# A change to a kernel

A Trainium2 kernel in raw Bass. Each change is traced through the code before it is run; then its result is given, and at the end why.

## The inputs

From the reference program:

~~~python
D_MODEL = 1024
BATCH = 1
SEQ = 512
DEPTH = 2
GRID_W = 64
CTX_LEN = 256
D_MIX = D_MODEL
HEAD_DIM = 64
POOL_GROUPS = 4
POOL_WINDOWS = (2, 4, 8, 16)
POOL_DIM = D_MIX // 4
POOL_GROUP_DIM = POOL_DIM // POOL_GROUPS
NA_HEADS = (D_MIX - POOL_DIM) // 2 // HEAD_DIM
NA_DIM = NA_HEADS * HEAD_DIM
NA_KH = 8
NA_KW = 16
RET_HEADS = (D_MIX - POOL_DIM - NA_DIM) // HEAD_DIM
RET_DIM = RET_HEADS * HEAD_DIM
RET_CHUNK = 128
D_FF = 2816
CONV_W = 3
ROPE_BASE = 10000.0
ROT_QUARTER = HEAD_DIM // 4
EPS = 1e-6
NEG_INF = -1e30
IN_SIZES = (POOL_DIM, NA_DIM, NA_DIM, NA_DIM, RET_DIM, RET_DIM, RET_DIM, RET_DIM)
IN_DIM = sum(IN_SIZES)
SPLIT_POINTS = tuple(int(s) for s in np.cumsum(IN_SIZES)[:-1])
DEPTH_2 = 1
MEM_TOKENS = 256
MLA_HEADS = 8
MLA_NOPE = 64
MLA_ROPE = 32
MLA_V = 64
MLA_Q_RANK = 256
MLA_KV_RANK = 128
Q_BLOCK = 128
HY_WIDTH = D_MODEL - MLA_HEADS * MLA_V
HY_ORDER = 2
HY_DIRS = 2
HY_BANDS = 16
HY_EMB = 1 + 2 * HY_BANDS
HY_FFN = 64
HY_TARGET = 1e-2
OFF_Q = 0
def setup_inputs(seed=0):
    out = dict(first_inputs(seed))
    for name, value in second_inputs(seed + 1).items():
        if name != "x":
            out[name + "_2"] = value
    return out
def setup_inputs(seed=0):
    import zlib
    import numpy as np
    out = dict(_drawn_inputs(seed))
    spreads = {}
    factors = {'norm1_g': 3.088,
     'na_rpb': 8.0,
     'ret_gn_g': 7.065,
     'norm2_g': 2.959,
     'conv_b': 2.903,
     'q_norm_g_2': 3.444,
     'hy_freq_2': 5.769,
     'attn_out_g_2': 3.779,
     'hy_out_g_2': 3.539,
     'cross_norm_g_2': 8.0,
     'mem_norm_g_2': 8.0,
     'ffn_norm_g_2': 2.827,
     'b_route_group_2': 23.953,
     'b_route_expert_2': 14.23,
     'final_norm_g_2': 7.795}
    for name, (base, spread) in spreads.items():
        noise = np.random.default_rng([zlib.crc32(name.encode()), seed]).standard_normal(out[name].shape)
        drawn = base * np.exp(spread * noise) if base else spread * noise
        out[name] = __import__('jax').numpy.asarray(drawn.astype(out[name].dtype))
    for name, factor in factors.items():
        out[name] = (out[name] * factor).astype(out[name].dtype)
    return out
~~~

## The kernel

This version passes the check below. Parts that the changes do not touch are left out, as marked.

~~~python
import contextlib
import dataclasses
import math
import numpy as np
import concourse.bass as bass
from concourse import mybir
from concourse.alu_op_type import AluOpType as ALU
F32 = mybir.dt.float32
F32R = mybir.dt.float32r
ACT = mybir.ActivationFunctionType
AX = mybir.AxisListType.X
P = 128
D = 1024
KT = D // P
S = 512
CTX = 256
# ... lines 17 to 28 left out
RING = 3
# ... lines 30 to 42 left out
CONVOLVED_AHEAD = 10
POOL, NAQ, NAK, RQ, RK, GATE, NAV, RV, NPX = 0, 2, 5, 8, 11, 14, 17, 20, 23
MIXED = (0, 1, 2, 3, 4, 8, 9, 10)
MQ, MKV, MKR, HY = 0, 2, 3, 4
# ... lines 47 to 86 left out
        self.at, self.n = {}, 0
    def add(self, name, count):
        self.at[name] = self.n
# ... lines 90 to 193 left out
    earlier = p < np.arange(P)[None, :]
# ... lines 195 to 215 left out
def lay_out(x):
# ... lines 217 to 224 left out
    both = np.concatenate([x[name][0].reshape(EXPERTS, KT, P, 256) for name in ("w_gate_2", "w_up_2")], axis=3)
# ... lines 226 to 234 left out
    route = np.concatenate([x["w_route_group_2"][0], x["w_route_expert_2"][0]], axis=1)
# ... lines 236 to 242 left out
        self.sem = nc.alloc_semaphore(name)
        self.base = self.n = 0
    def up(self, by=1):
        self.n += by
        return self.sem
    def at(self, k):
        return self.base + k
# ... lines 250 to 258 left out
    def __init__(self, need, weight, tiles, partitions, width, rows=None, first=0, onto=False, carry=False):
        self.need, self.weight, self.tiles, self.rows, self.onto, self.carry = need, weight, tiles, rows, onto, carry
        self.partitions, self.width, self.first = partitions, width, first
        self.pieces = [(a, b) for a, b in ((first, min(first + width, 512)), (512, first + width)) if a < b]
class Deferred:
# ... lines 264 to 267 left out
        self.squares, self.rstd = tiles_in(self.width, squares)[0:4], rstd[:, 0:self.width]
        self.rooms = rooms
        self.segments = [(0, S, CTX - self.first, 0)] + ([(S, T, 0, 1)] if need_ctx else [])
        self.area, self.offset = b.ps[:, 3072:4096], self.first
# ... lines 272 to 286 left out
    def square(self, act, k):
        squared, added = self.b.sig("squared"), self.b.sig("squares_added")
# ... lines 289 to 292 left out
    def add_squares(self, dve):
        squared, added = self.b.sig("squared"), self.b.sig("squares_added")
# ... lines 295 to 312 left out
    def mean(self, pe, area):
        added, summed = self.b.sig("squares_added"), self.b.sig("summed")
# ... lines 315 to 332 left out
        self.done, self.ready, self.sined = b.sig("features_done"), b.sig("reduced"), b.sig("sined")
# ... lines 334 to 361 left out
class PairNorm:
    offset = 0
    def __init__(self, b, rooms, totals, passing, rstd, first_rstd):
        self.b, self.rooms, self.totals, self.passing, self.rstd, self.first_rstd = b, rooms, totals, passing, rstd, first_rstd
# ... lines 366 to 374 left out
    def on_scalar(self, act):
        b = self.b
        squared, added, varied, rooted = b.sig("squared"), b.sig("squares_added"), b.sig("varied"), b.sig("rooted")
# ... lines 378 to 389 left out
            pe.wait_ge(b.sig("squares_added").sem, b.sig("squares_added").at(2 * KT - 2))
# ... lines 391 to 395 left out
    def on_vector(self, dve):
        b = self.b
        squared, added, varied, rooted, vstep = b.sig("squared"), b.sig("squares_added"), b.sig("varied"), b.sig("rooted"), b.sig("vector_step")
# ... lines 399 to 416 left out
        self.b, self.rooms, self.root = b, rooms, root
    def high(self, act, k):
        if k >= 4:
            act.wait_ge(self.b.sig("scaled").sem, self.b.sig("scaled").at(k - 3))
# ... lines 421 to 436 left out
class MemoryNorm:
    offset = 0
    def __init__(self, b, rooms, memory, squares, rstd, token_rstd):
        self.b, self.rooms, self.memory, self.squares, self.rstd, self.token_rstd = b, rooms, memory, squares, rstd, token_rstd
# ... lines 441 to 445 left out
    def high(self, act, k):
        value, gain = self.of(k)
        return act.activation(self.b.rounded(self.rooms[k][1]), value, ACT.Identity, scale=gain)
    def low(self, dve, k):
        (value, gain), (low, high) = self.of(k), self.rooms[k]
# ... lines 451 to 466 left out
        for root, area in ((self.rstd[0], self.areas[0]), (self.token_rstd, self.token_area), (self.rstd[1], self.areas[1])):
# ... lines 468 to 473 left out
def tiles_in(width, *areas):
    return [a[:, i * width:(i + 1) * width] for a in areas for i in range(a.shape[1] // width)]
# ... lines 476 to 480 left out
class ModulationProducts:
    def __init__(self, b, first, count, bank, partial, resident=None):
        self.b, self.first, self.count, self.partial, self.resident = b, first, count, partial, resident
# ... lines 484 to 487 left out
    def products(self, pe, n):
        b = self.b
        if self.resident:
            area, landed = self.resident[n]
            pe.wait_ge(landed, 16)
# ... lines 493 to 502 left out
        mm.then_inc(b.done.up(), 1)
# ... lines 504 to 508 left out
    def copy(self, act, n):
        act.wait_ge(self.b.done.sem, self.ends[n])
        if n >= 2:
            act.wait_ge(self.summed.sem, self.summed.at(n - 1))
        act.activation(self.partial[n % 2], self.partial_ps[n % len(self.partial_ps)], ACT.Copy).then_inc(self.copied.up(), 1)
# ... lines 514 to 519 left out
    def finish(self, dve):
        b, vstep = self.b, self.b.sig("vector_step")
        dve.wait_ge(self.summed.sem, self.summed.at(self.count))
        ps = self.sums_ps[:, 0:4 * self.count].rearrange("p (m s) -> p m s", s=2)
# ... lines 524 to 534 left out
class Builder:
    def __init__(self, nc, t, out):
# ... lines 537 to 539 left out
        def alloc(name, cols, twin=False):
            at = (nc.sbuf_base + 31) // 32 * 32
            area = nc.alloc_sbuf_tensor(name, [P, cols], F32)[:, :]
# ... lines 543 to 552 left out
        self.base = alloc("base", BASE_COLS)
        self.mods = alloc("mods", DEPTH * 2 * 48).rearrange("p (l s m) -> p l s m", l=DEPTH, s=2)
        self.gains = alloc("gains", DEPTH * 2 * 2 * KT).rearrange("p (l s n k) -> p l s n k", l=DEPTH, s=2, n=2)
        self.small = alloc("small", 128)
        self.work = alloc("work", 10872, twin=True)
        self.ps = nc.alloc_psum_tensor("ps", [P, 4096], F32)[:, :]
        self.ident = self.base[:, 0:P]
        self.ones = self.base[:, P:2 * P]
# ... lines 561 to 563 left out
        self.earlier = self.base[:, 3 * P + 10:4 * P + 10]
# ... lines 565 to 578 left out
        self.landed = [nc.alloc_semaphore(f"strip_landed_{i}") for i in range(RING)]
        self.done = self.sig("product_done")
        self.joined = None
    def sig(self, name):
        if name not in self.signals:
            self.signals[name] = Signal(self.nc, name)
        return self.signals[name]
# ... lines 586 to 595 left out
    def without_border(self):
        with self.nc.Block(no_gpsimd_drain=True) as block:
            self.joined = block
            yield
            self.joined = None
    def v(self, name, i=0, n=1):
        a = VEC[name] + i
# ... lines 603 to 608 stand in the diff
            if i >= RING:
                sp.wait_ge(self.done.sem, self.freed_at[i - RING])
            slot = i % RING
            sp.dma_start(self.ring[:, slot * STRIP:slot * STRIP + WIDTH[i]],
                         self.t["stream"][i, :, 0:WIDTH[i]]).then_inc(self.landed[slot], 16)
        self.issued = until
    def strip(self, pe, i):
        pe.wait_ge(self.landed[i % RING], 16 * (i // RING + 1))
        a = (i % RING) * STRIP
        return self.ring[:, a:a + WIDTH[i]]
    def rounded(self, area):
        return self.twins[area.tensor.name][:, area.offset:area.offset + area.shape[1]]
    def split_high(self, act, value, high):
        return act.activation(self.rounded(high), value, ACT.Copy)
    def high_of(self, n):
        return self.high[(n + self.turn) % 2][:, 0:WIDTH[n]]
    def split_ahead(self, count):
        views = []
        for n in range(len(self.freed_at), len(self.freed_at) + count):
# ... lines 628 to 650 left out
    def load(self, items):
        landed = self.sig("inputs_landed")
        with self.stage() as block:
            @block.scalar
            def _(act):
                for dst, src in items:
                    act.dma_start(dst, src).then_inc(landed.up(16), 16)
                act.wait_ge(landed.sem, landed.now())
        done, taken = self.done, self.sig("taken_by_vector")
    def project(self, units, strips, finish, sources, banks_each=1, prefetch=None, deferred=None, add=None, gpsimd=None,
                early=None, following_strip=False, loads=None, following_halves=False, after=None, beside=None, tiles_ahead=0):
        first = len(self.freed_at)
        done, taken = self.done, self.sig("taken_by_vector")
# ... lines 664 to 668 left out
        ends, evicted = [], []
# ... lines 670 to 698 left out
        with self.stage() as block:
            @block.tensor
            def _(pe):
                seen_strips, seen_tiles = 0, 0
                for i, u in enumerate(units):
# ... lines 704 to 711 left out
                    for j, tile in enumerate(u.tiles):
# ... lines 713 to 717 left out
                        if tile >= seen_tiles:
                            seen_tiles = tile + 1
                            if seen_tiles > tiles_ahead:
                                pe.wait_ge(tile_low.sem, tile_low.at(seen_tiles - tiles_ahead))
# ... lines 722 to 789 left out
    def attention(self, heads, nq, width, depth, q, k, v, outs, scale, tmp, modulation=None, prefetch=None, ahead=0, normed_pairs=None, paired=None,
# ... lines 791 to 793 left out
        exped, normed, turned = self.sig("exponentials"), self.sig("normalised"), self.sig("turned")
# ... lines 795 to 807 left out
        squared, summed = self.sig("squared"), self.sig("summed")
# ... lines 809 to 812 left out
        next_high = self.sig("next_high")
# ... lines 814 to 964 left out
    def start(self):
        landed, done = self.sig("inputs_landed"), self.sig("conditioned")
# ... lines 967 to 990 left out
        work = ModulationProducts(self, 0, MOD_FIRST, self.bank(0), tiles_in(256, self.work[:, 0:512]), self.first_modulation)
# ... lines 992 to 1012 left out
        rooms = list(zip(tiles_in(T + 2, w[:, 0:KT * (T + 2)]), tiles_in(T + 2, self.xn)))
# ... lines 1014 to 1045 left out
    def load_bias(self, queue, l, u):
        landed = self.sig(f"bias_landed_{u % 4}")
        queue.dma_start(self.bias_rooms[:, (u + 2) % 4, :, 0:256], self.t["bias"][12 * l + u].rearrange("p (e k) -> p e k", e=2)).then_inc(landed.up(16), 16)
    def windows(self, pool, n, areas, need_ctx):
# ... lines 1050 to 1058 left out
        for level in range(2 + 2 * n):
            dst = sums[level % 2]
            if level > 0:
                src, half = sums[(level + 1) % 2], 2 ** (level - 1)
# ... lines 1063 to 1071 left out
        for a, b, _ in runs:
            settle(pool, pool.tensor_tensor(px[:, n, a:b], padded[:, a:b], px[:, n, a:b], ALU.subtract), step)
    def neighbourhood(self, l, need_ctx):
# ... lines 1075 to 1091 left out
        exped, inverted, normed = self.sig("exponentials"), self.sig("sums_inverted"), self.sig("normalised")
        turned, copied, valued, stored = self.sig("turned"), self.sig("turned_copied"), self.sig("valued"), self.sig("stored")
# ... lines 1094 to 1103 left out
        projected, evicted, shifted = self.done, self.sig("taken_by_vector"), self.sig("tile_shifted")
# ... lines 1105 to 1325 left out
    def retention(self, l, need_ctx):
        px, vr = self.px, self.vr
        w = self.work
        at = [0]
# ... lines 1330 to 1340 left out
        at[0] = 1560
# ... lines 1342 to 1350 left out
        landed, vstep = self.sig("inputs_landed"), self.sig("vector_step")
        powered, masked, scored = self.sig("powered"), self.sig("masked"), self.sig("scored")
        turned, decayed, updated = self.sig("turned"), self.sig("keys_decayed"), self.sig("state_updates")
        carried, queried = self.sig("states_carried"), self.sig("queries_decayed")
        weighed, valued, stored = self.sig("weighed"), self.sig("valued"), self.sig("stored")
        squared, varied, logged, rooted, gated = self.sig("squared"), self.sig("varied"), self.sig("logged"), self.sig("rooted"), self.sig("gated")
# ... lines 1357 to 1368 left out
        with self.stage() as block:
# ... lines 1370 to 1451 left out
            def _(act):
# ... lines 1453 to 1461 left out
                for p in range(3):
                    for d, name in enumerate(("decay_pf", "decay_pb")):
                        act.activation(qtab[:, d, p, :], qramp[d], ACT.Exp, scale=self.v((name, l), p)).then_inc(powered.up(), 1)
                def square(p):
# ... lines 1466 to 1468 left out
                    act.activation(sq[p % 2][:, 0:qw], px[:, RQ + p, 0:qw], ACT.Square).then_inc(squared.up(), 1)
# ... lines 1470 to 1474 left out
                def root(p):
                    act.wait_ge(logged.sem, logged.at(p + 1))
                    act.activation(rstd[p % 2][:, 0:qw], rstd[p % 2][:, 0:qw], ACT.Exp, scale=-0.5).then_inc(rooted.up(), 1)
# ... lines 1478 to 1489 left out
            def _(pool):
                pool.wait_ge(powered.sem, powered.at(6))
                settle(pool, pool.tensor_tensor(mask, factors[0], factors[1], ALU.mult), masked)
                pool.tensor_tensor(mask, mask, diag.unsqueeze(1).to_broadcast([P, HEADS, P]), ALU.add).then_inc(masked.up(), 1)
# ... lines 1494 to 1504 left out
            def _(dve):
# ... lines 1506 to 1534 left out
                ready = [2, 2, 4, 6, 6]
                for n, step in enumerate(steps):
                    dve.wait_ge(updated.sem, updated.at(ready[n]))
# ... lines 1538 to 1554 left out
                def gate(p):
                    t = px[:, RQ + p, 0:qw]
                    dve.wait_ge(squared.sem, squared.at(p + 1))
# ... lines 1558 to 1567 left out
                weigh(2)
                gate(0)
                store(1)
                gate(1)
                normalise(0)
                store(2)
# ... lines 1574 to 1583 stand in the diff
            def after(dve, i):
                if 1 <= i <= LOWS_AHEAD:
                    dve.wait_ge(next_high.sem, next_high.at(i))
                    next_sources.low(dve, i - 1)
        def finish(eng, i, ps):
            for a, b, gate in segments:
                if gate is None:
                    ins = eng.tensor_tensor(residual(i)[:, a:b], ps[:, a:b], residual(i)[:, a:b], ALU.add)
                else:
                    ins = eng.scalar_tensor_tensor(out=residual(i)[:, a:b], in0=ps[:, a:b], scalar=gate(i), in1=residual(i)[:, a:b],
                                                   op0=ALU.mult, op1=ALU.add)
            return ins
        self.project(units, 4, finish, banks_each=2, prefetch=prefetch, add=add, gpsimd=gpsimd, after=after,
                     following_strip=bool(next_sources), following_halves=bool(next_sources), tiles_ahead=tiles_ahead,
                     sources=[(src(k)[:, 0:width], room) for k, room in zip(range(KT), rooms or tiles_in(width, self.work))])
# ... lines 1599 to 1605 left out
        rooms = list(zip(lows, tiles_in(width + 2, self.xn)))[0:KT]
        return Deferred(self, l, 1, need_ctx, self.work[:, 3088:6176], self.big[:, FT * width:FT * width + width], rooms)
    def ffn_up(self, l, need_ctx, deferred):
        width = T if need_ctx else S
        base = 0 if need_ctx else CTX
# ... lines 1611 to 1620 left out
        done, evicted, shifted, convolved = self.sig("product_done"), self.sig("scaled"), self.sig("shifted"), self.sig("convolved")
# ... lines 1622 to 1636 left out
        down_sources, tiles_ahead = self.down_sources(l, width)
        next_high = self.sig("next_high")
# ... lines 1639 to 1642 left out
        with self.stage() as block:
# ... lines 1644 to 1647 left out
            def _(pe):
                for i, c in halves_of:
# ... lines 1650 to 1653 left out
                    if i >= 2:
                        pe.wait_ge(evicted.sem, evicted.at(2 * (i - 2) + c + 1))
# ... lines 1656 to 1664 left out
                    mm.then_inc(done.up(), 1)
# ... lines 1666 to 1671 left out
            def _(act):
                def high(i, c):
                    self.strip(act, first + i)
                    act.wait_ge(done.sem, done.at(2 * (i - 1) + c + 1))
                    act.activation(high_w[c], half(i, c)[0], ACT.Copy).then_inc(strip_high.up(), 1)
                def shift(i, c):
                    act.wait_ge(evicted.sem, evicted.at(2 * i + c + 1))
# ... lines 1679 to 1688 left out
                for i, c in halves_of:
# ... lines 1690 to 1694 left out
                    if c == 1 and 0 <= i - 2 < tiles_ahead:
                        act.wait_ge(gated.sem, gated.at(len(runs) * (i - 1)))
                        self.split_high(act, *down_sources[i - 2]).then_inc(next_high.up(), 1)
# ... lines 1698 to 1760 left out
    def ffn_down(self, l, need_ctx):
        width = T if need_ctx else S
        g, segments = self.g, self.gates(l, 5, need_ctx)
# ... lines 1764 to 1771 left out
        sources, tiles_ahead = self.down_sources(l, width)
# ... lines 1773 to 1802 left out
        for dst, src in ((w[:, 10240:10240 + S + 5], self.t["hyena"]), (w[0:65, 6144:8192], self.t["filter"]), (w[:, 8192:10240], self.t["decay"]),
                         (w[:, 0:6144], self.t["dft"])):
            sp.dma_start(dst, src).then_inc(self.hyena_landed, 16)
    def hyena_filters(self):
# ... lines 1807 to 1812 left out
        norm, next_high = self.pair_norm, self.sig("next_high")
        h = self.features
        ex = [self.xn[:, 1536 + i * S:1536 + (i + 1) * S] for i in range(2)]
        done, vstep = self.sig("product_done"), self.sig("vector_step")
        exped, multiplied, combined = self.sig("exponentials"), self.sig("multiplied"), self.sig("combined")
# ... lines 1818 to 1908 left out
    def second_projection(self):
# ... lines 1910 to 1919 left out
        rooms = [self.xn[:, a:a + S] for a in (4096, 5120, 5632)]
# ... lines 1921 to 1928 left out
        def after(dve, i):
# ... lines 1930 to 1934 left out
    def convolve_centre(self, act, i, out):
        src, weight, bias = self.p2[:, HY + i, :], self.v("hy_cw", 12 + i), self.v("hy_cb", i)
        act.activation(out[:, 0:256], src[:, 0:256], ACT.Identity, scale=weight, bias=bias)
        return act.activation(out[:, 256:512], src[:, 256:512][:, ::-1], ACT.Identity, scale=weight, bias=bias)
    def convolve_sides(self, dve, i, c):
        src, before, after = self.p2[:, HY + i, :], self.v("hy_cw", i), self.v("hy_cw", 24 + i)
# ... lines 1941 to 1948 left out
        rooms = [(w[:, 6144 + k * S:6144 + (k + 1) * S], xn[:, k, :]) for k in range(KT)]
# ... lines 1950 to 1953 left out
    def hyena(self):
# ... lines 1955 to 1959 left out
        done, vstep, conv, turned = self.sig("product_done"), self.sig("vector_step"), self.sig("convolved"), self.sig("turned")
        copied, centre, skip_in = self.sig("copied"), self.sig("centred"), self.sig("inputs_landed")
        squared, summed = self.sig("squared"), self.sig("summed")
# ... lines 1963 to 1965 left out
        with self.stage() as block:
# ... lines 1967 to 1976 left out
            def _(pe):
                for i in range(12):
# ... lines 1979 to 1982 left out
                    src = cv[i % 4] if i >= CONVOLVED_AHEAD else p2[:, HY + i, :]
# ... lines 1984 to 2012 left out
        with self.stage() as block:
# ... lines 2014 to 2034 left out
            def _(act):
                for n, tiles in enumerate(latent):
                    act.activation(latent_rstd[n], latent_rstd[n], ACT.Exp, scale=-0.5)
                    for m in tiles:
                        gain = self.v("q_g", m - MQ) if m != MKV else self.v("kv_g")
# ... lines 2040 to 2090 left out
        squared, rooted, normed = self.sig("squared"), self.sig("rooted"), self.sig("normalised")
        ss, rs = self.small[:, 0:4], self.small[:, 4:8]
        views = self.split_ahead(2)
        next_high, lows_made, table_landed = self.sig("next_high"), self.sig("low_parts_made"), self.sig("table_landed")
# ... lines 2095 to 2133 left out
    def latent_queries_and_keys(self, q, kk, v):
# ... lines 2135 to 2147 left out
        done, copied, exchanged = self.done, self.sig("copied"), self.sig("rows_exchanged")
# ... lines 2149 to 2152 left out
        with self.stage() as block:
# ... lines 2154 to 2193 left out
            def _(act):
                for n, (kind, h) in enumerate(units):
                    act.wait_ge(done.sem, ends[n])
                    act.activation(dst[kind](h), place(n), ACT.Copy).then_inc(copied.up(), 1)
# ... lines 2198 to 2233 left out
    def load_memory(self, sp):
        self.memory, self.memory_landed = self.bigs(0, KT, 256), self.nc.alloc_semaphore("memory_landed")
        sp.dma_start(self.memory, self.t["memory"]).then_inc(self.memory_landed, 16)
    def mixed_projection(self):
# ... lines 2238 to 2241 left out
        rooms = list(zip([mix[:, k, :] for k in (4, 5, 6, 7, 0, 1, 2, 3)], self.hyena_high() + tiles_in(S, w[:, 0:4 * S])))
        next_high = self.sig("next_high")
        self.stream_squares, self.memory_squares = w[:, 7680:8192], w[:, 8192:8448]
        passing, memory_passing = tiles_in(S, w[:, 4096:5632]), tiles_in(256, w[:, 5632:6400])
        squared, added = self.sig("squared"), self.sig("squares_added")
# ... lines 2247 to 2249 left out
        def square(act, i):
# ... lines 2251 to 2253 left out
            src, total, passes = (self.memory, self.memory_squares, memory_passing) if i < KT else (self.x, self.stream_squares, passing)
            if m >= 4:
                act.wait_ge(added.sem, added.at(i // KT * 7 + m - 3))
            act.activation(total if m == 0 else passes[(m - 1) % 3], src[:, m, :], ACT.Square).then_inc(squared.up(), 1)
            if i < KT:
                memory_norm.high(act, i).then_inc(next_high.up(), 1)
        def after(dve, i):
            if i < KT:
                dve.wait_ge(next_high.sem, next_high.at(i + 1))
                memory_norm.low(dve, i)
        def add_squares(pool):
            for i in range(2 * KT):
                m = i % KT
                total, passes = (self.memory_squares, memory_passing) if i < KT else (self.stream_squares, passing)
                pool.wait_ge(squared.sem, squared.at(i + 1))
# ... lines 2269 to 2275 left out
        rooms = list(zip(tiles_in(256, self.big[:, 12288:14336]), tiles_in(256, self.big[:, 2048:4096])))
        rooms += [(w[:, 2048 + k * S:2048 + (k + 1) * S], xn[:, k, :]) for k in range(KT)]
        return MemoryNorm(self, rooms, self.memory, (self.memory_squares, self.stream_squares), (w[:, 8448:8704], w[:, 8704:9216]), self.small[:, 0:2])
    def memory_attention(self):
# ... lines 2280 to 2298 left out
        self.project(units, 12, finish, sources=norm.rooms, deferred=norm, early=KT, tiles_ahead=KT)
        self.output_high = tiles_in(S, w[:, 3072:7168])
        self.sparse = SparseExperts(self)
        self.attention(
            MEM_HEADS, 4, 256, 2,
            q=lambda h, i: [q[:, 2 * h + d, i * P:(i + 1) * P] for d in range(2)],
            k=lambda h: [[(0, 256, keys[:, 2 * h + d, :])] for d in range(2)],
            v=lambda h, j, n: v[:, j, h * 256 + n * P:h * 256 + (n + 1) * P],
            outs=lambda h: [o[:, 2 * h + n, :] for n in range(2)],
            scale=1.0 / 16, tmp=self.work, prefetch=self.sparse.load_beside_attention, ahead=2,
            next_tiles=[(6 + 4 * (m // 2), 2 * (m // 2) + 2, o[:, m, :], self.output_high[m]) for m in range(6)])
# ... lines 2310 to 2317 stand in the diff
            self.sparse.load_beside_projection(sp)
            sp.wait_ge(landed.sem, landed.now())
        def square(act, m):
# ... lines 2321 to 2333 stand in the diff
        tmp = self.work[:, 4 * D:7168]
        at = [0]
        def take(*dims):
            n = int(np.prod(dims))
            a = tmp[:, at[0]:at[0] + n]
            at[0] += n
            return a.rearrange("p (a b) -> p a b", a=dims[0]) if len(dims) > 1 else a
        logits = take(4, 36)
        one_g, ex, picked = take(4, 4), take(4, 4), take(4, 32)
# ... lines 2343 to 2350 left out
        self.slot_of = self.small[:, 16:48].bitcast(mybir.dt.uint32).rearrange("p (v n) -> p v n", v=2)
        self.slot_scale = self.small[:, 48:80].rearrange("p (v n) -> p v n", v=2)
        self.crowded = self.small[:, 80:81].bitcast(mybir.dt.int32)
        self.last_tokens = self.small[:, 81:82]
        nobody = float(NOBODY)
        done, vstep, exped, ready = self.sig("product_done"), self.sig("vector_step"), self.sig("exponentials"), self.sig("argued")
        turned, token_copied, stored = self.sig("turned"), self.sig("gated"), self.sig("outputs_stored")
        self.comb_dram = self.nc.dram_tensor("combine", [EXPERTS, S], F32, kind="Internal").ap()
# ... lines 2359 to 2377 stand in the diff
                        pe.wait_ge(token_copied.sem, token_copied.at(t - 1))
# ... lines 2379 to 2390 stand in the diff
                    for h in range(2):
                        mm = pe.matmul(table_ps[64 * h:64 * h + 64, :], here[:, c, t, :], values[:, c, t, h].rearrange("p v n -> p (v n)"),
                                       start=i == 0, stop=i == 7)
# ... lines 2394 to 2408 stand in the diff
            @block.vector
            def _(dve):
                def do(ins):
                    settle(dve, ins, vstep)
                def first_best(hot, values, best, n):
                    do(dve.tensor_tensor(hot, values, wide(best, n), ALU.is_equal))
# ... lines 2415 to 2425 stand in the diff
                do(ins)
                g, e = logits[:, :, 0:4], logits[:, :, 4:36]
                do(dve.reduce_max(top, g, AX))
                dve.tensor_tensor(ex, g, wide(top, 4), ALU.subtract).then_inc(ready.up(), 1)
                first_best(one_g, g, top, 4)
                for i in range(GROUPS):
                    ins = dve.tensor_tensor(picked[:, :, i * 8:(i + 1) * 8], e[:, :, i * 8:(i + 1) * 8], one_g[:, :, i:i + 1].to_broadcast([P, 4, 8]), ALU.mult)
# ... lines 2433 to 2441 left out
                dve.tensor_tensor(p2, v2, v1, ALU.subtract).then_inc(ready.up(), 1)
                for i in range(GROUPS):
                    r = slice(i * 8, (i + 1) * 8)
                    hot = one_g[:, :, i:i + 1].to_broadcast([P, 4, 8])
# ... lines 2446 to 2449 left out
                dve.wait_ge(exped.sem, exped.at(2))
# ... lines 2451 to 2471 left out
                do(dve.reduce_max(crowd[:, 0:1], rank_ps[:, 128:160], AX))
# ... lines 2473 to 2477 left out
                for i in range(GROUPS):
                    ins = dve.tensor_tensor(comb[:, :, i * 8:(i + 1) * 8], weight, one_g[:, :, i:i + 1].to_broadcast([P, 4, 8]), ALU.mult)
                do(ins)
                dve.wait_ge(tabled.sem, tabled.at(1))
                dve.tensor_scalar(self.slot_of.rearrange("p v n -> p (v n)"), table_ps[:, 0:32], nobody, None, ALU.add).then_inc(slotted.up(), 1)
                dve.tensor_scalar(self.last_tokens, table_ps[:, 15:16], nobody, None, ALU.add)
                do(dve.tensor_copy(self.slot_scale.rearrange("p v n -> p (v n)"), table_ps[:, 32:64]))
            @block.gpsimd
            def _(pool):
                pool.wait_ge(stored.sem, stored.at(16))
                pool.wait_ge(slotted.sem, slotted.at(1))
                self.sparse.gather(pool, 0)
# ... lines 2490 to 2496 stand in the diff
            return engine.value_load(self.crowded[0:1, 0:1], min_val=0, max_val=1)
        with self.stage() as block:
            @block.sync
            def _(sp):
                with sp.If(flag(sp) == 0):
                    sparse.sync(sp)
# ... lines 2503 to 2505 left out
            def _(pe):
                with pe.If(flag(pe) == 0):
                    sparse.tensor(pe)
# ... lines 2509 to 2511 left out
            def _(act):
                with act.If(flag(act) == 0):
                    sparse.scalar(act)
# ... lines 2515 to 2528 left out
    def finish(self):
# ... lines 2530 to 2534 left out
        turned, summed, squared, rooted = self.sig("turned"), self.sig("summed"), self.sig("squared"), self.sig("rooted")
        vstep, ready, stored, paired = self.sig("vector_step"), self.sig("normalised"), self.sig("outputs_stored"), self.sig("rows_added")
# ... lines 2537 to 2539 left out
        with self.stage() as block:
# ... lines 2541 to 2552 left out
            def _(pool):
                for t in range(4):
                    pool.wait_ge(self.sparse.shares_landed[t], 16)
                    pool.tensor_tensor(rows[:, 0, t, :], rows[:, 0, t, :], rows[:, 1, t, :], ALU.add).then_inc(paired.up(), 1)
            @block.vector
            def _(dve):
# ... lines 2559 to 2564 left out
                def normalise(t):
                    dve.wait_ge(rooted.sem, rooted.at(t + 1))
                    settle(dve, dve.reciprocal(rs[:, t:t + 1], rs[:, t:t + 1]), vstep)
                    dve.scalar_tensor_tensor(out=y[:, t, :], in0=y[:, t, :], scalar=rs[:, t:t + 1], in1=self.last_gain,
                                             op0=ALU.mult, op1=ALU.mult).then_inc(ready.up(), 1)
# ... lines 2570 to 2575 left out
            def _(act):
                act.activation(self.small[:, 124:125], self.ones[:, 0:1], ACT.Sqrt)
                for t in range(4):
                    act.wait_ge(summed.sem, summed.at(t + 1))
                    settle(act, act.activation(sq[t % 2], y[:, t, :], ACT.Square, accum_out=ss[:, t:t + 1]), squared)
                    act.activation(rs[:, t:t + 1], ss[:, t:t + 1], ACT.Sqrt, scale=1.0 / D, bias=EPS).then_inc(rooted.up(), 1)
            @block.sync
            def _(sp):
                for t in range(4):
                    sp.wait_ge(ready.sem, ready.at(t + 1))
                    sp.dma_start(self.out[t * P:(t + 1) * P, :], y[:, t, :]).then_inc(stored.up(16), 16)
                sp.wait_ge(stored.sem, stored.at(64))
    def second(self):
        self.paired_sources()
        self.hyena_filters()
        self.second_projection()
        self.hyena()
# ... lines 2593 to 2599 stand in the diff
class Paired:
    tile: object
@dataclasses.dataclass
class NormedPairs:
    tiles: object
    areas: list
    root: object
class DenseExperts:
    turns = EXPERTS // 2
    def __init__(self, b):
# ... lines 2610 to 2617 left out
        self.gu_landed = [nc.alloc_semaphore(f"dense_gate_up_landed_{i}") for i in range(2)]
# ... lines 2619 to 2622 left out
        (self.summed, self.rooted, self.inverted, self.normed, self.comb_turned, self.comb_copied, self.comb_stored) = (
            nc.alloc_semaphore("dense_" + n) for n in ("summed", "rooted", "inverted", "normed", "combine_turned", "combine_copied", "combine_stored"))
        (self.up_done, self.silued, self.hidden_done, self.down_done, self.added, self.weighed) = (
            nc.alloc_semaphore("dense_" + n) for n in ("up_done", "silu_done", "hidden_done", "down_done", "added", "silu_weighed"))
    def sync(self, sp):
# ... lines 2628 to 2631 left out
        def load_dn(it, e):
            sp.dma_start(self.dn[e].rearrange("p k c -> p (k c)"), t[bass.ds(it * 2 + e, 1), :, 4096:6144].rearrange("a p c -> (a p) c"))\
                .then_inc(self.dn_landed[e], 16)
        def load_comb(it, e):
            sp.dma_start(self.comb[e], self.b.comb_dram[bass.ds(it * 2 + e, 1), :].to_broadcast([P, S])).then_inc(self.comb_landed[e], 16)
        for landed in self.b.sparse.gu_landed[0:5] + self.b.sparse.gu_rest_landed[0:5] + self.b.sparse.dn_landed[0:6]:
            sp.wait_ge(landed, 16)
# ... lines 2639 to 2654 left out
    def tensor(self, pe):
        b = self.b
        pe.matmul(b.bank(7), b.ones, b.squares, start=True, stop=True).then_inc(self.summed, 1)
# ... lines 2658 to 2662 left out
        with pe.Fori(0, self.turns) as it:
# ... lines 2664 to 2673 left out
            for half in range(2):
                for e in range(2):
# ... lines 2676 to 2678 left out
                    for d in range(4):
                        if e == 0 and half == 1:
                            pe.wait_ge(self.added, it * 8 + d + 1)
# ... lines 2682 to 2686 left out
    def scalar(self, act):
        act.wait_ge(self.summed, 1)
        act.activation(self.rstd, self.b.bank(7), ACT.Sqrt, scale=1.0 / D, bias=EPS).then_inc(self.rooted, 1)
# ... lines 2690 to 2696 left out
    def vector(self, dve):
# ... lines 2698 to 2703 left out
        dve.wait_ge(b.sparse.gu_landed[4], 16)
        dve.wait_ge(b.sparse.gu_rest_landed[4], 16)
        dve.wait_ge(b.sparse.dn_landed[4], 16)
        for k in range(KT):
            dve.scalar_tensor_tensor(out=self.xn[:, k, :], in0=b.x[:, k, :], scalar=b.v("ffn_g", k), in1=self.rstd, op0=ALU.mult, op1=ALU.mult).then_inc(self.normed, 1)
        with dve.Fori(0, self.turns) as it:
# ... lines 2710 to 2718 left out
            for d in range(8):
                dve.wait_ge(self.down_done, it * 8 + d + 1)
                dve.tensor_tensor(b.x[:, d, :], b.bank(4 + d % 4), b.x[:, d, :], ALU.add).then_inc(self.added, 1)
    def gpsimd(self, pool):
# ... lines 2723 to 2726 left out
        pool.memset(self.b.sparse.result[1], 0.0).then_inc(self.cleared, 1)
        for t, landed in enumerate(self.b.sparse.shares_landed):
            pool.memset(self.b.big[:, 8192 + 2 * t * D:8192 + 2 * (t + 1) * D], 0.0).then_inc(landed, 16)
        pool.wait_ge(self.cleared, 2)
class SparseExperts:
    pairs = EXPERTS // 2
    def __init__(self, b):
# ... lines 2734 to 2745 left out
        self.gu_landed = [nc.alloc_semaphore(f"gate_up_landed_{i}") for i in range(6)]
        self.gu_rest_landed = [nc.alloc_semaphore(f"gate_up_rest_landed_{i}") for i in range(6)]
# ... lines 2748 to 2750 left out
        self.stored = [nc.alloc_semaphore(f"rows_stored_{i}") for i in range(2)]
# ... lines 2752 to 2756 left out
    def load_half_gu(self, sp, e, half):
        landed = (self.gu_landed, self.gu_rest_landed)[half][e % 6]
        sp.dma_start(self.gu_at[e % 6][:, half * 2048:(half + 1) * 2048], self.b.t["experts"][e, :, half * 2048:(half + 1) * 2048]).then_inc(landed, 16)
# ... lines 2760 to 2762 left out
    def load_dn(self, sp, e):
        sp.dma_start(self.dn_at[e % 6], self.b.t["experts"][e, :, 4096:6144]).then_inc(self.dn_landed[e % 6], 16)
    def load_beside_attention(self, sp):
        self.load_gu(sp, 0)
        self.load_gu(sp, 4)
        self.load_dn(sp, 4)
    def load_beside_projection(self, sp):
        self.load_gu(sp, 1)
        self.load_gu(sp, 2)
    def load_beside_routing(self, sp):
        self.load_dn(sp, 0)
        self.load_dn(sp, 1)
# ... lines 2775 to 2781 stand in the diff
            sp.wait_ge(self.up_half_done, n - 2)
            for e in range(2):
                self.load_half_gu(sp, 2 * n + e, 0)
            sp.wait_ge(self.up_done, n - 2)
            for e in range(2):
                self.load_half_gu(sp, 2 * n + e, 1)
            sp.wait_ge(self.down_done, n - 2)
            for e in range(2):
                self.load_dn(sp, 2 * n + e)
    def tensor(self, pe):
        b = self.b
        def turn_rows(n):
            pe.wait_ge(self.gathered[n % 2], 16 * (n // 2 + 1))
# ... lines 2795 to 2800 stand in the diff
            pe.wait_ge(self.rows_copied, n + 1)
            for half, half_landed, half_done in ((0, self.gu_landed, self.up_half_done), (1, self.gu_rest_landed, self.up_done)):
                for s in slots:
                    pe.wait_ge(half_landed[s], landed)
                for k in range(4 * half, 4 * half + 4):
# ... lines 2806 to 2812 left out
            for k in range(2):
                mm = pe.transpose(b.bank(3)[:, k * P:(k + 1) * P], self.hidden[:, k * P:(k + 1) * P], b.ident)
            mm.then_inc(self.hidden_turned, 1)
            pe.wait_ge(self.hidden_copied, n + 1)
            for s in slots:
                pe.wait_ge(self.dn_landed[s], landed)
# ... lines 2819 to 2830 left out
    def vector(self, dve):
        b = self.b
        gain = b.v("ffn_g", 0, KT).unsqueeze(2).to_broadcast([P, KT, P])
        def copy_rows(n):
            dve.wait_ge(self.rows_turned, n + 1)
            dve.tensor_tensor(self.rows_t, b.ps[:, 0:D].rearrange("p (k s) -> p k s", k=KT), gain, ALU.mult).then_inc(self.rows_copied, 1)
# ... lines 2837 to 2854 left out
    def gpsimd(self, pool):
# ... lines 2856 to 2873 left out
        for t, landed in enumerate(self.shares_landed):
            pool.dma_start(b.big[:, 8192:16384].rearrange("p (e t c) -> p e t c", e=2, t=4)[:, :, t, :],
                           self.out_dram.rearrange("(e t p) c -> p e t c", e=2, t=4)[:, :, t, :]).then_inc(landed, 16)
# ... lines 2877 to 2896 left out
~~~

## The check

Each version is built for the chip and then run in the instruction-level simulator with its race detector on. The run must end, and the outputs must be finite and agree with the reference within bounds. A version can fail by a data race, a semaphore race, a deadlock, NaN or inf, wrong values, a read of memory that it has not written, or a refusal by the build. The simulator fills memory that was never written with NaN and refuses most reads of bytes that still belong to an earlier tile.

## Change 1, to the kernel above

~~~diff
--- before.py
+++ after.py
@@ -603,6 +603,9 @@
         return self.vec[:, a:a + n]
     def bank(self, b, width=512, rows=P, first=0):
         return self.ps[first:first + rows, b * 512:b * 512 + width]
+    def keep_multiplying(self, pe, area, count):
+        for _ in range(count):
+            pe.matmul(area, self.ones, self.base[:, 0:area.shape[1]], start=True, stop=True)
     def load_strips(self, sp, most=RING):
         until = min(len(self.freed_at) + most, STRIPS)
         for i in range(self.issued, until):
@@ -1574,10 +1577,10 @@
                 gate(2)
                 normalise(1)
                 normalise(2)
-    def output_projection(self, src, segments, residual, prefetch=None, add=None, gpsimd=None, next_sources=None, tiles_ahead=0, rooms=None):
+    def output_projection(self, src, segments, residual, prefetch=None, add=None, gpsimd=None, next_sources=None, tiles_ahead=0, rooms=None, after=None):
         width = segments[-1][1]
         units = [Unit([m // 2], halves(m), range(KT), P, width) for m in range(KT)]
-        next_high, after = self.sig("next_high"), None
+        next_high = self.sig("next_high")
         if next_sources:
             def add(act, i):
                 next_sources.high(act, i).then_inc(next_high.up(), 1)
@@ -2310,8 +2313,8 @@
         self.route_weights = self.work[:, 7680:7968].rearrange("p (k c) -> p k c", k=KT)
         self.counting, self.last_gain = self.work[:, 10240:10752], self.big[:, 16384:16384 + D]
         self.squares = self.work[:, 7168:7680]
-        passing = tiles_in(S, self.work[:, 0:3 * S])
-        squared, added, landed = self.sig("squared"), self.sig("squares_added"), self.sig("inputs_landed")
+        passing = self.passing = tiles_in(S, self.work[:, 8192:8192 + 3 * S])
+        squared, added, landed, scaled = self.sig("squared"), self.sig("squares_added"), self.sig("inputs_landed"), self.sig("scaled")
         def prefetch(sp):
             for dst, src in ((self.route_weights, self.t["route"]), (self.counting, self.t["counting"]), (self.last_gain, self.t["last_gain"])):
                 sp.dma_start(dst, src).then_inc(landed.up(16), 16)
@@ -2321,13 +2324,22 @@
             if m >= 4:
                 act.wait_ge(added.sem, added.at(m - 3))
             act.activation(self.squares if m == 0 else passing[(m - 1) % 3], self.x[:, m, :], ACT.Square).then_inc(squared.up(), 1)
+            if m == KT - 2:
+                act.activation(self.small[:, 124:125], self.ones[:, 0:1], ACT.Sqrt)
+        def scale_weights(dve, m):
+            if m == 3:
+                gain = self.v("ffn_g", 0, KT).unsqueeze(2).to_broadcast([P, KT, 36])
+                dve.wait_ge(landed.sem, landed.at(48))
+                dve.tensor_tensor(self.route_weights, self.route_weights, gain, ALU.mult).then_inc(scaled.up(), 1)
         def add_squares(pool):
             pool.wait_ge(squared.sem, squared.at(1))
-            for m in range(1, KT):
+            for m in range(1, KT - 1):
                 pool.wait_ge(squared.sem, squared.at(m + 1))
                 settle(pool, pool.tensor_tensor(self.squares, self.squares, passing[(m - 1) % 3], ALU.add), added)
-        self.output_projection(lambda k: o[:, k, :], [(0, S, None)], lambda m: self.x[:, m, :], prefetch=prefetch, add=square, gpsimd=add_squares,
-                               tiles_ahead=6, rooms=self.output_high)
+        with self.without_border():
+            self.output_projection(lambda k: o[:, k, :], [(0, S, None)], lambda m: self.x[:, m, :], prefetch=prefetch, add=square, gpsimd=add_squares,
+                                   tiles_ahead=6, rooms=self.output_high, after=scale_weights)
+            self.route()
     def route(self):
         w, x = self.route_weights, self.x
         tokens = self.work[:, 0:4 * D].rearrange("p (t c) -> p t c", t=4)
@@ -2359,19 +2371,28 @@
         self.tokens_dram = self.nc.dram_tensor("token_rows", [S, D], F32, kind="Internal").ap()
         summed, rooted, scaled, slotted = self.sig("summed"), self.sig("rooted"), self.sig("scaled"), self.sig("slotted")
         chose, ranked, valued, tabled = self.sig("combined"), self.sig("ranked"), self.sig("valued"), self.sig("tabled")
+        last_square = self.passing[(KT - 2) % 3]
         wide = lambda a, n: a.unsqueeze(2).to_broadcast([P, 4, n])
         rank = lambda n: self.rank[:, 8 - n:8].unsqueeze(1).to_broadcast([P, 4, n])
-        log_ps, sum_ps, rank_ps, table_ps = self.bank(0, 144), self.bank(1, 4), self.bank(2, 160), self.bank(3, 64)
+        log_ps, sum_ps, rank_ps, table_ps = self.bank(5, 144), self.bank(3, 4), self.bank(0, 160), self.bank(2, 64)
+        rows_ps, logit_rows = self.bank(1, S, 36), self.work[0:36, 3584:4096]
+        projected, evicted, squared, added = self.done, self.sig("taken_by_vector"), self.sig("squared"), self.sig("squares_added")
+        totalled, rows_copied = self.sig("squares_totalled"), self.sig("logit_rows_copied")
         with self.stage() as block:
             @block.tensor
             def _(pe):
+                pe.wait_ge(scaled.sem, scaled.at(0))
+                for k in range(KT):
+                    pe.wait_ge(evicted.sem, evicted.at(k + 1 - KT))
+                    mm = pe.matmul(rows_ps, w[:, k, :], x[:, k, :], start=k == 0, stop=k == KT - 1)
+                mm.then_inc(done.up(), 1)
+                pe.wait_ge(totalled.sem, totalled.at(1))
                 for t in range(4):
-                    mm = pe.matmul(sum_ps[:, t:t + 1], self.squares[:, t * P:(t + 1) * P], self.ones[:, 0:1], start=True, stop=True)
+                    mm = pe.matmul(sum_ps[:, t:t + 1], self.squares[:, t * P:(t + 1) * P], self.ones[:, 0:1], start=t == 0, stop=t == 3)
                 mm.then_inc(summed.up(), 1)
-                pe.wait_ge(scaled.sem, scaled.at(1))
+                pe.wait_ge(rows_copied.sem, rows_copied.at(1))
                 for t in range(4):
-                    for k in range(KT):
-                        mm = pe.matmul(log_ps[:, t * 36:(t + 1) * 36], x[:, k, t * P:(t + 1) * P], w[:, k, :], start=k == 0, stop=k == KT - 1)
+                    mm = pe.transpose(log_ps[:, t * 36:(t + 1) * 36], logit_rows[:, t * P:(t + 1) * P], self.ident[0:36, 0:36])
                 mm.then_inc(done.up(), 1)
                 for t in range(4):
                     if t >= 2:
@@ -2379,12 +2400,14 @@
                     for k in range(KT):
                         mm = pe.transpose(self.ps[:, 2048 + (t % 2) * 1024 + k * P:2048 + (t % 2) * 1024 + (k + 1) * P], x[:, k, t * P:(t + 1) * P], self.ident)
                     mm.then_inc(turned.up(), 1)
+                self.keep_multiplying(pe, self.bank(1), 3)
                 pe.wait_ge(chose.sem, chose.at(1))
                 for t in range(5):
                     for j in range(min(t + 1, 4)):
                         mm = pe.matmul(rank_ps[:, t * 32:(t + 1) * 32], self.earlier if j == t else self.ones,
                                        chosen[:, j, :], start=j == 0, stop=j == min(t, 3))
                 mm.then_inc(ranked.up(), 1)
+                self.keep_multiplying(pe, self.bank(1), 2)
                 pe.wait_ge(valued.sem, valued.at(1))
                 for i in range(8):
                     c, t = divmod(i, 4)
@@ -2394,15 +2417,18 @@
                 mm.then_inc(tabled.up(), 1)
             @block.scalar
             def _(act):
+                act.wait_ge(done.sem, done.at(1))
+                act.activation(logit_rows, rows_ps, ACT.Copy).then_inc(rows_copied.up(), 1)
                 act.wait_ge(summed.sem, summed.at(1))
                 act.activation(rstd, sum_ps, ACT.Sqrt, scale=1.0 / D, bias=EPS).then_inc(rooted.up(), 1)
                 for t in range(4):
+                    if t == 2:
+                        act.wait_ge(ready.sem, ready.at(1))
+                        act.activation(ex, ex, ACT.Exp).then_inc(exped.up(), 1)
                     act.wait_ge(turned.sem, turned.at(t + 1))
                     act.activation(tokens[:, t, :], self.ps[:, 2048 + (t % 2) * 1024:3072 + (t % 2) * 1024], ACT.Copy).then_inc(token_copied.up(), 1)
                 act.wait_ge(token_copied.sem, token_copied.at(4))
                 act.dma_start(self.tokens_dram.rearrange("(t p) c -> p t c", p=P), tokens).then_inc(stored.up(16), 16)
-                act.wait_ge(ready.sem, ready.at(1))
-                act.activation(ex, ex, ACT.Exp).then_inc(exped.up(), 1)
                 act.wait_ge(ready.sem, ready.at(2))
                 act.activation(p2, p2, ACT.Exp).then_inc(exped.up(), 1)
                 act.wait_ge(stored.sem, stored.at(16))
@@ -2415,11 +2441,12 @@
                     do(dve.tensor_tensor(hot, hot, rank(n), ALU.mult))
                     do(dve.reduce_max(m, hot, AX))
                     do(dve.tensor_tensor(hot, hot, wide(m, n), ALU.is_equal))
-                gain = self.v("ffn_g", 0, KT).unsqueeze(2).to_broadcast([P, KT, 36])
-                dve.tensor_tensor(w, w, gain, ALU.mult).then_inc(scaled.up(), 1)
+                dve.wait_ge(squared.sem, squared.at(0))
+                dve.wait_ge(added.sem, added.at(0))
+                dve.tensor_tensor(self.squares, self.squares, last_square, ALU.add).then_inc(totalled.up(), 1)
                 dve.wait_ge(rooted.sem, rooted.at(1))
                 do(dve.reciprocal(rstd, rstd))
-                dve.wait_ge(done.sem, done.at(1))
+                dve.wait_ge(done.sem, done.at(2))
                 for t in range(4):
                     ins = dve.scalar_tensor_tensor(out=logits[:, t, :], in0=log_ps[:, t * 36:(t + 1) * 36], scalar=rstd[:, t:t + 1],
                                                    in1=self.v("route_b", t * 36, 36), op0=ALU.mult, op1=ALU.add)
@@ -2490,7 +2517,10 @@
                 self.sparse.gather(pool, 1)
             @block.sync
             def _(sp):
+                sp.wait_ge(projected.sem, projected.at(0))
                 self.sparse.load_beside_routing(sp)
+                sp.wait_ge(totalled.sem, totalled.at(1))
+                self.sparse.load_dn(sp, 5)
     def experts(self):
         sparse, dense = self.sparse, DenseExperts(self)
         def flag(engine):
@@ -2593,7 +2623,6 @@
         self.latent_attention()
         self.mixed_projection()
         self.memory_attention()
-        self.route()
         self.experts()
         self.finish()
 @dataclasses.dataclass
@@ -2775,7 +2804,6 @@
         self.load_gu(sp, 3)
         self.load_dn(sp, 2)
         self.load_dn(sp, 3)
-        self.load_dn(sp, 5)
     def sync(self, sp):
         self.load_gu(sp, 5)
         for n in range(3, self.pairs):
@@ -2795,6 +2823,7 @@
             for k in range(KT):
                 mm = pe.transpose(b.ps[:, k * P:(k + 1) * P], self.rows[n % 2][:, k * P:(k + 1) * P], b.ident)
             mm.then_inc(self.rows_turned, 1)
+        b.keep_multiplying(pe, b.bank(7), 4)
         turn_rows(0)
         for n in range(self.pairs):
             slots, landed = [(2 * n + e) % 6 for e in range(2)], 16 * (n // 3 + 1)
~~~

### Trace

1. The hunks in order.
 - `keep_multiplying`: new helper; matmuls of `self.ones` against `self.base[:, 0:width]` into a PSUM area.
 - `output_projection`: takes `after` as a parameter.
 - Memory projection setup: `passing` moves from `work[:, 0:1536]` to `work[:, 8192:9728]`; `scaled` is named.
 - `square`/`scale_weights`/`add_squares`: a Sqrt to `small[:, 124:125]`, the gain multiply moved to unit 3, one Pool add fewer; projection and `route` placed under `without_border`.
 - `route` tensor part: logits as rows in bank 1, sums in bank 3, transposed logits in bank 5, ranks in bank 0, table in bank 2; new waits on `evicted`, `totalled`, `rows_copied`.
 - Filler matmuls on bank 1, twice.
 - Scalar: copy of logit rows, first Exp moved to t == 2.
 - Vector: final add of squares, wait on `done.at(2)`.
 - Sync: waits on `projected` and `totalled`; `load_dn(sp, 5)` moved.
 - `self.route()` removed from `second`; four filler matmuls on bank 7 in the expert stage.

2. Squares. Are all eight summed once? Act writes m=0 into `self.squares`, m=1..7 into `passing[(m-1)%3]`: slots 0,1,2,0,1,2,0. m=4 waits `added.at(1)`, m=7 waits `added.at(4)`, so slot 0 was read by add 4 before m=7 overwrites it. Pool adds m=1..6. The Vector engine adds `self.passing[(KT - 2) % 3]` = `passing[6 % 3]` = slot 0, the m=7 square, after `squared.at(0)` and `added.at(0)`. With the bases standing at the end of the projection these are the eighth square and the sixth add. Eight terms, each once.

3. Gain. `dve.wait_ge(landed.sem, landed.at(48))` covers three loads of 16, the full count, which is what the Trainium skill's DMA page requires before data counts as landed. PE waits `scaled.at(0)` before reading `w`. The lines that set the bases inside a joined block are left out; `at(k)` returns `base + k`, and the negative argument in `evicted.at(k + 1 - KT)` makes sense only if the base moves between stages.

4. Row matmuls. For k=0 the wait is base-7, the first eviction; for k=7 it is base, the eighth. `w[:, k, :]` is [128, 36], `x[:, k, :]` is [128, 512], and the output `bank(1, S, 36)` is [36, 512], one bank of 2 KiB. Does an eviction still read bank 1? The bank choice in `project` is left out; with `banks_each=2` and one piece of 512, even banks are the natural reading, but this stays unprinted.

5. `logit_rows` is `work[0:36, 3584:4096]`, which is `output_high[1]` and also part of `tokens[:, 3, :]`. Act writes it after `done.at(1)`, later in PE order than all projection matmuls. Token copy t=3 overwrites it after `turned.at(4)`, later than the PE transposes that read it. Both orders hold.

6. Sums: `start=t == 0, stop=t == 3` into columns 0..3 of bank 3. The PSUM page says the first clears the bank's bits and a later matmul overwrites where its bit is clear, so columns 1 to 3 are written fresh.

7. Transposed logits. `log_ps` is `self.bank(5, 144)`, that is `ps[:, 2560:2704]`. PE writes `log_ps[:, t * 36:(t + 1) * 36]` for t=0..3 and raises `done` for the second time. DVE waits `rooted.at(1)`, the reciprocal and `done.at(2)`, then reads `in0=log_ps[:, t * 36:(t + 1) * 36]` four times.
 Does anything else land in bank 5? The next PE loop writes `self.ps[:, 2048 + (t % 2) * 1024 + k * P: ...]`. By hand:
 - t=0: k=0 gives 2048:2176, k=3 gives 2432:2560, k=4 gives 2560:2688, k=5 gives 2688:2816, k=7 gives 2944:3072.
 - t=1: 3072:4096, banks 6 and 7.
 - t=2: 2048:3072 again.
 So at t=0, k=4 overwrites columns 2560:2688 of `log_ps`, and k=5 the remaining 2688:2704.

8. Is that overwrite held back until DVE has read? After `mm.then_inc(done.up(), 1)` the loop opens with `if t >= 2:` and its wait `token_copied.at(t - 1)`; t=0 and t=1 wait for nothing. No DVE signal stands between the second `done` and these transposes; PE's first wait on DVE there is `chose.at(1)`, after all four token transposes. The `rows_copied` wait came earlier and orders Act only. `ready.at(1)` is waited on by Act at t == 2, too late for t=0. In the version before, `log_ps` was bank 0, outside 2048:4096, so the missing wait was harmless there.
 On the machine PE issues four transposes into bank 4 and then writes bank 5, while DVE wakes on `done` and makes four dependent-on-PSUM reads. The two engines touch the same bytes unordered, and the PSUM page describes same-bank, same-quadrant accesses by two engines as a collision, not an arbitrated wait.

9. Remaining places. Filler on bank 1 follows the `rows_copied` wait, so Act's read is finished. Rank bank 0 and table bank 2 come after all evictions. The moved Exp waits on `ready.at(1)`, which needs `done.at(2)` and `rooted`, neither depending on token copies: no cycle. `load_dn(sp, 5)` waits `totalled`, which follows all uses of `passing`. `ident[0:36, 0:36]` matches a 36-partition input and a [128, 36] output. The bank 7 filler precedes `turn_rows(0)`, which writes banks 0 and 1.

10. Weighing. The bookkeeping of squares, gain and loads closes. The overlap of `log_ps` with the first token transpose is present on every schedule, since no edge orders DVE's read before PE's write. If the detector did not stop it, overwritten logits could also give wrong values, but the unordered access comes first. The forecast is a data race in PSUM bank 5.

Verdict before the run: it fails with a data race (chance of passing: 4 in 100).

### Result

The version failed with a data race.

~~~text
PsumBankConflict: PSUM bank conflict (core 0): DVE READ(ps) and the earlier PE WRITE(ps) both use PSUM bank 5, partitions 0-31, and nothing orders them: the earlier instruction is PE instruction #12198 and engine DVE is only synchronized with PE instructions through #12190.
Prior Instruction I-20987 :  PE Matmult out=[dt.float32@ps_set+2944:[[4096, 128], [1, 128]]] in=[dt.float32@base_set:[[560, 128], [1, 128]], dt.float32@h_set+5376:[[6144, 128], [1, 128]]] start_tensor_calc=True stop_tensor_calc=True is_transpose=True tile_size=(128, 128) tile_position=(0, 0)  update:S[turned]++1
Current Instruction I-21081 : DVE TensorScalarPtr wait:S[product_done]>=348 out=[dt.float32@work_set+4096:[[10872, 128], [1, 36]]] in=[dt.float32@ps_set+2560:[[4096, 128], [1, 36]], dt.float32@work_set+5228:[[10872, 128], [1, 1]], dt.float32@vec_set+1037:[[1181, 128], [1, 36]]] op0=AluOpType.mult reverse0=False op1=AluOpType.add reverse1=False apply_transpose=False is_tensor_scalar_addr=False is_scalar_tensor_tensor=True is_tensor_tensor_scan=False negate_second_output=False 
~~~

## Trying a fix

Steps 7 and 8 found it: DVE's read at ps+2560 (bank 5) is ordered only through PE #12190, while token transpose #12198 writes ps+2944. `log_ps` needs a bank outside 4 to 7; bank 2 suits, because `table_ps` is written only after `valued`, and `sum_ps` in bank 3 stays separate.

~~~diff
--- before.py
+++ after.py
@@ -2375,5 +2375,5 @@
         wide = lambda a, n: a.unsqueeze(2).to_broadcast([P, 4, n])
         rank = lambda n: self.rank[:, 8 - n:8].unsqueeze(1).to_broadcast([P, 4, n])
-        log_ps, sum_ps, rank_ps, table_ps = self.bank(5, 144), self.bank(3, 4), self.bank(0, 160), self.bank(2, 64)
+        log_ps, sum_ps, rank_ps, table_ps = self.bank(2, 144), self.bank(3, 4), self.bank(0, 160), self.bank(2, 64)
         rows_ps, logit_rows = self.bank(1, S, 36), self.work[0:36, 3584:4096]
         projected, evicted, squared, added = self.done, self.sig("taken_by_vector"), self.sig("squared"), self.sig("squares_added")
~~~

Token transposes keep banks 4 to 7, fillers bank 1, ranks bank 0. Before PE writes logits into bank 2 it has waited for all eight evictions, and the table matmuls reuse that bank only after `valued`, which follows the logits reads. No wait or count changes. The remaining risk is a second fault hidden behind the first: an early load over a room still in use, or a base in a left-out line of the joined block. Passing is likely. Chance of passing: 80 in 100.

The patched version passed the check.

The passing run confirms that, with `log_ps` in bank 2, no unordered access is left that the simulator sees; the patched version was not run on a chip. The patch cures the fault and gives up no overlap or hunk of the change. That `valued` follows the logits reads rests on left-out lines, which the pass bears out. The other hunks were not tested alone.

## Why change 1 failed

The deciding rule is in the message and on the PSUM page of the Trainium skill: two engines on one bank and quadrant need an order, even at disjoint columns. Before the change, the choice of bank protected these lines, not a wait. That page measures a PE write against a DVE read as `PSUM_COLLISION` with wrong data, so a chip could meet both if the two accesses overlap in time. The write that the message names is at other columns than the read, but the k=4 and k=5 transposes of step 7 write the bytes of `log_ps` itself, so DVE could also read token values in place of logits without any access at the same time.

The trace in hindsight. The forecast was right. Steps 7 and 8 decided it and hold: the t=0 column ranges, then the finding that PE's first wait on DVE after the second `done` is `chose.at(1)`.

Step 3 on the signal bases, step 4 on the projection's banks ("the natural reading") and step 9 on the place of `load_dn(sp, 5)` rested on left-out lines. The patched version keeps all three unchanged, so the simulator objects to none of them; a chip run was not made.

To carry over. When a PSUM result is moved to another bank, work out the bank and quadrants of the other accesses near it. Where one of them shares a bank and quadrant with an access to the moved result by another engine, find the chain of waits that orders the two; disjoint columns do not suffice, while another bank or another quadrant does.
